# A change to a kernel

A Trainium2 kernel in raw Bass. Each change is traced through the code before it is run; then its result is given, and at the end why.

## The inputs

From the reference program:

~~~python
D_MODEL = 1024
BATCH = 1
SEQ = 256
DEPTH = 1
HEAD_DIM = 128
HEADS_PER_GROUP = 4
ATTN_GROUPS = ((128, 1), (512, 4), (2048, 16))
N_ATTN_GROUPS = len(ATTN_GROUPS)
ATTN_HEADS = HEADS_PER_GROUP * N_ATTN_GROUPS
ATTN_QK_WIDTH = ATTN_HEADS * HEAD_DIM
ATTN_OUT_WIDTH = HEADS_PER_GROUP * HEAD_DIM
BLOCK = 128
ROPE_THETA = 500000.0
ROPE_DIM = HEAD_DIM // 4
SSM_WIDTH = 512
SSM_GROUP = 16
SSM_GROUPS = SSM_WIDTH // SSM_GROUP
SSM_STATE = 64
DT_MIN = 0.001
DT_MAX = 0.1
D_FF = -(-8 * D_MODEL // (3 * 256)) * 256
PLE_DIM = 256
EPS = 1e-6
IN_WIDTH = 3 * ATTN_QK_WIDTH + SSM_WIDTH + 2 * D_MODEL
DEPTH_2 = 2
GRID_W = 64
CTX_LEN = 256
N_MIXERS = 4
Q_BLOCK = 128
ROPE_THETA_2 = 10000.0
NORM_EPS = 1e-6
CONV_WIDTH = 31
CONV_PAD = CONV_WIDTH // 2
GQA_HEADS = 16
GQA_KV_HEADS = 4
GQA_GROUP = GQA_HEADS // GQA_KV_HEADS
GQA_HEAD_DIM = D_MODEL // GQA_HEADS
POOL_WINDOWS = (2, 4, 8, 16)
POOL_GROUP = D_MODEL // len(POOL_WINDOWS)
MLA_HEADS = 16
MLA_NOPE = 64
MLA_V = 64
def setup_inputs(seed=0):
    out = dict(first_inputs(seed))
    for name, value in second_inputs(seed + 1).items():
        if name != "x":
            out[name + "_2"] = value
    return out
def setup_inputs(seed=0):
    import zlib
    import numpy as np
    out = dict(_drawn_inputs(seed))
    spreads = {}
    factors = {'g_mix': 3.822,
     'a_re': 8.0,
     'a_im': 3.353,
     'log_dt': 3.443,
     'b_re': 4.783,
     'b_im': 4.719,
     'c_re': 4.659,
     'c_im': 4.687,
     'ctx_2': 4.027,
     'norm1_g_2': 5.177,
     'conv_b_dw_2': 8.0,
     'conv_ln_g_2': 5.015,
     'conv_ln_b_2': 8.0,
     'gqa_q_norm_2': 8.0,
     'gqa_k_norm_2': 8.0}
    for name, (base, spread) in spreads.items():
        noise = np.random.default_rng([zlib.crc32(name.encode()), seed]).standard_normal(out[name].shape)
        drawn = base * np.exp(spread * noise) if base else spread * noise
        out[name] = __import__('jax').numpy.asarray(drawn.astype(out[name].dtype))
    for name, factor in factors.items():
        out[name] = (out[name] * factor).astype(out[name].dtype)
    return out
~~~

## The kernel

This version passes the check below. Parts that the changes do not touch are left out, as marked.

~~~python
from contextlib import ExitStack
import numpy as np
import concourse.bass as bass
from concourse import mybir
ALU = mybir.AluOpType
ACT = mybir.ActivationFunctionType
F32 = mybir.dt.float32
F32R = mybir.dt.float32r
I32 = mybir.dt.int32
AX_X = mybir.AxisListType.X
P = 128
TR = 8
D = 1024
KD = D // P
T1 = 256
# ... lines 16 to 22 left out
NCHUNK = 64
# ... lines 24 to 39 left out
PHASES = [("in", 28), ("glu", 4), ("attnproj", 2), ("out", 4), ("ffn", 22), ("down", 11), ("ple", 5),
          ("pw1", 8), ("pw2", 4), ("ff1a", 16), ("ff2a", 16), ("qkv", 6), ("wo", 4), ("ff1b", 16), ("ff2b", 16)]
# ... lines 42 to 55 left out
        self.least = l
def each_block(eng, phase, body, roll=True, first=0):
    b0, n = FIRST[phase], COUNT[phase]
    l = first
    while l < n:
        if roll and l >= 4 and (b0 + l) % 4 == 0 and n - l >= 8:
            quads = (n - l - 1) // 4
            with eng.Fori(0, quads) as i:
                for k in range(4):
                    body(Pos(b0 + l + k, l + k, i))
            l += 4 * quads
        else:
            body(Pos(b0 + l, l))
            l += 1
# ... lines 70 to 76 left out
MOD_ROW = [(0, 0), (0, 1), (0, 2), (0, 3), (0, 4), (0, 5), (1, 0), (1, 1), (1, 2), (1, 4), (1, 3), (1, 5)]
MOD_BANK = [2, 2, 6, 6, 6, 4, 0, 0, 0, 3, 2, 5]
TURN_BANK = [3, 3, 7, 7, 7, 5, 1, 1, 1, 7, 7, 6]
MOD_SUM = {0: 14336, 1: 18432, 6: 12288, 7: 14336, 8: 18432, 9: 18432}
MOD_COLLECT = [0, 1, 6, 7, 8, 9]
CONSTS = [("ident", 128), ("ones", 128), ("halves", 128), ("rotg", 128), ("invf", 1),
          ("gmix", 8), ("gffn", 8), ("gfinal", 8), ("convb", 8), ("lng", 8), ("lnb", 8), ("g1", 16), ("g2", 16),
          ("bmod", 96), ("qn", 1), ("kn", 1), ("dskip", 16), ("lr", 16), ("li", 16), ("ldt", 16), ("cc", 16)]
CW = sum(w for _, w in CONSTS)
def program(nc, I, out):
    ctx = ExitStack()
    with ctx:
        def sb(name, shape, dt=F32):
            return ctx.enter_context(nc.sbuf_tensor(name, shape, dt))
        def sem(name):
            return ctx.enter_context(nc.semaphore(name))
# ... lines 93 to 100 stand in the diff
        at = 0
        for name, w in CONSTS:
            C[name] = cst[:, at:at + w]
            at += w
        rope = sb("rope", [P, 2, T1])
        rstd = sb("rstd", [P, 512])
        sp = sb("sp", [P, 24, 16])
        mods = sb("mods", [P, 2, MODS, 2])
        amul = sb("amul", [P, 8, 2])
        scc = sb("scc", [P, 46])
        stat = sb("stat", [P, 64])
        A = sb("A", [P, 22016])
        def area(start, n):
            return A[:, start:start + n]
# ... lines 115 to 145 left out
        hid1 = area(0, DFF // P * T1)
# ... lines 147 to 150 left out
        hid = area(0, 32 * 512)
        rl = area(16384, 1024).rearrange("p (r w) -> p r w", r=2)
# ... lines 153 to 159 left out
        mr1 = sb("modraw1", [P, 3, 1024])
        mw1 = sb("modrow1", [P, 2, 256])
# ... lines 162 to 167 left out
        decay = sb("decay", [P, 256])
# ... lines 169 to 180 left out
        pb = [ctx.enter_context(nc.psum_tensor(f"bank{n}", [P, 512], F32)) for n in range(8)]
        landed = [sem(f"raw_landed{n}") for n in range(RAW)]
        whi_ready = sem("whi_ready")
        wlo_ready = sem("wlo_ready")
        block_done = sem("block_done")
        bank_done = sem("bank_done")
# ... lines 187 to 216 left out
        evac = {name: sem("evac_" + name) for name, _ in PHASES}
# ... lines 218 to 264 left out
        hlo_ready = sem("hidden_lo_ready")
# ... lines 266 to 283 left out
        fin_rstd = sem("final_rstd")
        fin_spread = sem("final_rstd_spread")
        fin_done = sem("final_norm_done")
        ctx_spread = sem("ctx_rstd_spread")
        lrstd_ready = sem("ln_rstd_ready")
        lspread_done = sem("ln_rstd_spread")
        cen_ready = sem("centred_ready")
        vsq_ready = sem("var_sq_ready")
        vsum_done = sem("var_sum_done")
        lstd_ready = sem("ln_std_ready")
        lnx_ready = sem("ln_scaled_ready")
        lns_ready = sem("ln_silu_ready")
        lny_ready = sem("ln_silu_product_ready")
        lnhi_ready = sem("ln_hi_ready")
# ... lines 298 to 303 stand in the diff
        gq_rs = sem("gq_reciprocals")
        gq_sp = sem("gq_spread")
        gq_n = sem("gq_normed")
        gq_cos = sem("gq_cosine_part")
        gq_rot = sem("gq_rotated")
        gq_ready = sem("gq_ready")
        block = ctx.enter_context(nc.Block())
        def cols(w, lo, n, kn=KD):
            return w.rearrange("(c p) m -> p c m", p=P)[:, 0:kn, bass.ds(lo, n)]
        def rows(w, k0):
            return w.rearrange("(c p) m -> p c m", p=P)[:, bass.ds(k0, 2), :]
        def in_col(l):
            if l < Q0:
                return 3 * QKW + 256 * l
# ... lines 318 to 320 left out
        def source(phase, p):
# ... lines 322 to 340 left out
            if phase in ("ff1a", "ff1b"):
                return cols(I["w_ff1"][int(phase == "ff1b")], 256 * l, 256)
            if phase in ("ff2a", "ff2b"):
                return rows(I["w_ff2"][int(phase == "ff2b")], 2 * l)
# ... lines 345 to 354 left out
        def _(sync):
            def load(phase, p):
                if p.least >= 4 or FIRST[phase] >= 4:
                    sync.wait_ge(wlo_ready, p.b - 3)
                src = source(phase, p)
                dst = raw[:, p.k, :].rearrange("p (c m) -> p c m", c=src.shape[1])
                sync.dma_start(dst, src).then_inc(landed[p.k], 16)
# ... lines 362 to 377 left out
            for name, _ in PHASES:
# ... lines 379 to 467 left out
                if name == "ff1b":
# ... lines 469 to 473 left out
                    each_block(sync, name, lambda p: load(name, p), first=8)
                    continue
                each_block(sync, name, lambda p: load(name, p))
            for u in range(4):
                sync.wait_ge(evac["ff2b"], 2 * (u + 1))
# ... lines 479 to 490 left out
        def ring(at, u):
            return area(at + 512 * (u % 4), 512).rearrange("p (a t) -> p a t", a=2)
        def flat(at, u):
            return area(at + 512 * (u % 4), 512)
# ... lines 495 to 503 left out
        def quad_sums(pe, out_, s, w, first, last):
            tiles = 128 // w
            for a in range(tiles):
                for q in range(4):
                    x0 = 4 * w * a + w * q
                    mm = pe.matmul(out_[32 * q:32 * q + 32, :], C["ones"][:, 0:32], s[:, x0:x0 + w],
                                   start=(first and a == 0), stop=(last and a == tiles - 1))
# ... lines 511 to 530 left out
        def hi_parts(act, r):
            for u in range(NU[r]):
                act.wait_ge(n_ready, NBASE[r] + u + 1)
                act.activation(ahi[:, 512 * u:512 * u + 512], flat(NB_AT[r], u), ACT.Copy).then_inc(nhi_ready, 1)
        def lo_part(eng, r, u):
            eng.wait_ge(nhi_ready, NBASE[r] + u + 1)
            eng.tensor_tensor(alo[:, 512 * u:512 * u + 512], flat(NB_AT[r], u),
                              ahi[:, 512 * u:512 * u + 512].bitcast(F32), ALU.subtract).then_inc(nlo_ready, 1)
        def modulated(act, r, layer, shift):
            for u in range(NU[r]):
                nb = ring(NB_AT[r], u)
                act.wait_ge(n_ready, NBASE[r] + u + 1)
                for a in range(2):
                    c, t = (u, a) if NU[r] == 8 else (2 * u + a, 0)
                    x0 = 512 * u + 256 * a
                    i = act.activation(ahi[:, x0:x0 + 256], nb[:, a, :], ACT.Identity,
                                       bias=mods[:, layer, 8 * shift + c, t:t + 1])
                i.then_inc(nhi_ready, 1)
        def wait_norm(pe, r, kc=None):
            n = NU[r] if kc is None else (kc // 2 + 1 if NU[r] == 4 else kc + 1)
            pe.wait_ge(nlo_ready, NBASE[r] + n)
# ... lines 552 to 555 left out
        def half(bank, m):
            return pb[bank][:, 256 * m:256 * m + 256]
# ... lines 558 to 565 left out
        def _(act):
            chain = [0]
            def link(ins):
                chain[0] += 1
                ins.then_inc(ach, 1)
                act.wait_ge(ach, chain[0])
            def hi(p_b, q, k):
                b, kk, qq = p_b + 2, (k + 2) % 4, q + (k + 2) // 4
                act.wait_ge(landed[kk], qq * 16 + 16)
                act.wait_ge(block_done, p_b + 1)
                act.activation(whi[:, k % 2, :], raw[:, kk, :], ACT.Copy).then_inc(whi_ready, 1)
            def ahead(p):
                if not (p.least + 2 >= COUNT[ph[0]] and ph[0] == PHASES[-1][0]):
                    hi(p.b, p.q, p.k)
            ph = ["in"]
# ... lines 581 to 585 left out
            for b in range(2):
                act.wait_ge(landed[b], 16)
                act.activation(whi[:, b, :], raw[:, b, :], ACT.Copy).then_inc(whi_ready, 1)
# ... lines 589 to 612 left out
            def attention_pt(n):
# ... lines 614 to 616 left out
                for kt in range(1 + n % 2):
                    c = act.activation(pt[:, 384 * kt:384 * kt + 384], pb[2 + kt][:, 0:384], ACT.Copy)
                c.then_inc(pt_ready, 1)
            def attention_out(n):
                c0 = 2048 + 256 * (n // 2) + 128 * (n % 2)
                act.wait_ge(o_done, n + 1)
                act.activation(ahi[:, c0:c0 + 128], pb[6][:, 0:128], ACT.Copy).then_inc(ohi_ready, 1)
# ... lines 624 to 631 left out
            def chunk_inputs(j):
                act.wait_ge(evac["in"], 2)
                u4 = ssm_u.rearrange("p (c j) k -> p c j k", c=4)
                for s in range(4):
                    act.activation(u4[32 * s:32 * s + 32, :, j, :],
                                   u_s[32 * j:32 * j + 32, :, :].rearrange("p c (k s) -> p c k s", s=4)[:, :, :, s],
                                   ACT.Copy).then_inc(u4_ready, 1)
            def wv_copies(c):
# ... lines 640 to 642 left out
                for s in range(2):
                    i = act.activation(wv[:, s, :, :], pb[2 + 2 * s][:, :].rearrange("p (j w) -> p j w", j=4), ACT.Copy)
# ... lines 645 to 653 left out
            def yhi(c):
                act.wait_ge(gelu_ready, 16 * (c // 2 + 1))
                act.activation(ahi[:, 3072 + 256 * c:3328 + 256 * c], u_s[:, c, :], ACT.Copy).then_inc(yhi_ready, 1)
            def mod_rows(n):
# ... lines 658 to 663 left out
                act.activation(mw1[:, n % 2, :], pb[MOD_BANK[n]][:, 0:256], ACT.Copy).then_inc(modrow_ready, 1)
            for l in range(28):
# ... lines 666 to 668 left out
                bank = pb[l % 2][:, :].rearrange("p (a t) -> p a t", a=2)
                act.wait_ge(block_done, p.b + 1)
                if l < Q0:
                    act.activation(u_s[:, 2 * l:2 * l + 2, :], bank, ACT.Copy).then_inc(evac["in"], 1)
                    if l == 1:
                        rotary_sines()
                elif l < K0:
                    act.activation(q_s[:, 2 * (l - Q0):2 * (l - Q0) + 2, :], bank, ACT.Copy).then_inc(evac["in"], 1)
                elif l < V0:
                    act.activation(k_s[:, 2 * (l - K0):2 * (l - K0) + 2, :], bank, ACT.Copy).then_inc(evac["in"], 1)
                elif l < GATE0:
                    act.activation(v_s[:, :, 256 * (l - V0):256 * (l - V0) + 256], bank, ACT.Copy)\
                       .then_inc(evac["in"], 1)
                else:
                    if l == GATE0:
                        act.wait_ge(y_done, NBATCH)
                    act.activation(gates[:, 2 * (l - GATE0):2 * (l - GATE0) + 2, :], bank, ACT.Tanh, scale=0.5)\
# ... lines 686 to 696 left out
            ph[0] = "glu"
            def after_glu(l):
                p = Pos(FIRST["glu"] + l, l)
                ahead(p)
                if l % 2:
                    act.wait_ge(block_done, p.b + 1)
# ... lines 703 to 711 left out
            def mix_hi(j):
                for n in (2 * j, 2 * j + 1):
                    act.wait_ge(mix_ready, n + 1)
                    act.activation(ahi[:, 512 * n:512 * n + 512], mix[:, 512 * n:512 * n + 512], ACT.Copy)\
                       .then_inc(mixhi_ready, 1)
            ph[0] = "attnproj"
# ... lines 718 to 721 left out
            ph[0] = "out"
            each_block(act, "out", but_last("out"))
# ... lines 724 to 727 left out
            ph[0] = "ffn"
            def act_ffn(p):
                ahead(p)
                if p.least % 2 == 0:
                    act.wait_ge(block_done, p.b + 1)
# ... lines 733 to 735 left out
            def hidden_hi(l, base, total, w, h, at, l_static):
# ... lines 737 to 739 left out
                if l_static + 2 >= 4:
                    act.wait_ge(block_done, base + l - 1)
                act.activation(ahi[:, at + w * s:at + w * s + w], h[:, bass.ds(w * (l + 2), w)], ACT.Copy)\
# ... lines 743 to 749 left out
            each_block(act, "ffn", act_ffn_last)
            ph[0] = "down"
# ... lines 752 to 757 left out
            each_block(act, "down", act_down, roll=False)
            act.wait_ge(p_landed, 16)
            act.activation(ahi[:, 3584:4096], pin, ACT.Copy).then_inc(phi_ready, 1)
            for u in range(4):
                act.wait_ge(evac["down"], u + 1)
                act.activation(ahi[:, 512 * u:512 * u + 512].rearrange("p (a t) -> p a t", a=2),
                               X[:, 0, 2 * u:2 * u + 2, :], ACT.Copy).then_inc(xhi_ready, 1)
            last_ahead("down")
            ph[0] = "ple"
            for l in range(5):
                p = Pos(FIRST["ple"] + l, l)
                but_last("ple")(p)
                act.wait_ge(block_done, p.b + 1)
                if l == 0:
                    for s in range(4):
                        c = act.activation(plep[:, 512 * s:512 * s + 512], pb[s][:, :], ACT.Copy)
# ... lines 774 to 792 left out
            ph[0] = "pw1"
# ... lines 794 to 798 left out
            def act_pw1(p):
# ... lines 800 to 803 left out
                if p.least % 2:
                    act.wait_ge(block_done, p.b + 1)
# ... lines 806 to 813 left out
            each_block(act, "pw1", act_pw1, roll=False)
# ... lines 815 to 822 left out
            for u in range(KD + 1):
# ... lines 824 to 826 left out
                    if u >= 4:
                        act.wait_ge(lny_ready, u - 3)
                    act.activation(csq[:, u % 4, :], cu, ACT.Sigmoid, scale=C["lng"][:, u:u + 1],
                                   bias=C["lnb"][:, u:u + 1])
                    act.activation(cu, cu, ACT.Identity, scale=C["lng"][:, u:u + 1], bias=C["lnb"][:, u:u + 1])\
                       .then_inc(lns_ready, 1)
                if u >= 1:
                    v = u - 1
                    act.wait_ge(lny_ready, v + 1)
                    act.activation(ahi[:, 512 * v:512 * v + 512], cacc[:, v, :, :].rearrange("p s t -> p (s t)"),
                                   ACT.Copy).then_inc(lnhi_ready, 1)
            mod_rows(4)
            ph[0] = "pw2"
            each_block(act, "pw2", but_last("pw2"))
# ... lines 841 to 859 stand in the diff
            modulated(act, 4, 0, 3)
            mod_rows(5)
            def up2(name, hbase, w, u_at):
                def body(p):
                    if p.least == COUNT[name] - 1:
                        for l in (-2, -1):
                            if w == 1024:
                                act.wait_ge(chunks_free, l + 3)
                            act.wait_ge(hid_sq, hbase + w // 512 * (l + 3))
                            hidden_hi(l, 0, 16, w, hid, u_at, l)
                    if name == "ff1a" and p.least in (6, 10, 14):
                        mod_rows(6 + (p.least - 6) // 4)
                    relus(p)
                    if name == "ff1b" and p.least == 0:
                        mod_rows(11)
                ph[0] = name
                each_block(act, name, body, roll=name != "ff1a")
            def down2(name, hbase, w, u_at):
                ph[0] = name
                base = FIRST[name]
                act.wait_ge(hid_sq, hbase + (32 if w == 1024 else 16))
                def body(p):
                    if p.least == 0:
                        act.wait_ge(block_done, base)
                    hidden_hi(p.l, base, 16, w, hid, u_at, p.least)
                    but_last(name)(p)
                each_block(act, name, body, roll=False)
# ... lines 887 to 903 left out
            ph[0] = "qkv"
            for l in range(6):
# ... lines 906 to 910 left out
                act.wait_ge(block_done, p.b + 1)
                if l == 0:
                    for m in range(2):
                        c = act.activation(kg[:, m, :], pb[m][:, :], ACT.Copy)
                elif l == 1:
                    for a in range(2):
                        c = act.activation(vg[:, 2 * a:2 * a + 2, :], pb[2 + a][:, :].rearrange("p (a w) -> p a w", a=2),
                                           ACT.Copy)
                else:
                    c = act.activation(qg[:, 2 * (l - 2):2 * (l - 2) + 2, :],
                                       pb[2 + l][:, :].rearrange("p (a t) -> p a t", a=2), ACT.Copy)
# ... lines 922 to 933 left out
            def gpt(i):
# ... lines 935 to 937 left out
                for s in range(1 if copied_on_dve(i) else 2):
                    act.activation(ptg[:, i % 2, 512 * s:512 * s + 512], pb[4 + s][:, :], ACT.Copy).then_inc(pt_ready, 1)
            def gout(c):
                act.wait_ge(o_done, TR + 2 * c + 2)
                act.activation(ahi[:, 256 * c:256 * c + 256], pb[6 + c % 2][:, 0:256], ACT.Copy).then_inc(ohi_ready, 1)
# ... lines 943 to 951 left out
            ph[0] = "wo"
            each_block(act, "wo", but_last("wo"))
# ... lines 954 to 957 left out
            up2("ff1b", 32, 512, 2048)
            down2("ff2b", 32, 512, 2048)
        @block.vector
        def _(dve):
            chain = [0]
            def link(ins):
                chain[0] += 1
                ins.then_inc(dch, 1)
                dve.wait_ge(dch, chain[0])
            def lo(p_b, k):
                dve.wait_ge(whi_ready, p_b + 3)
                dve.tensor_tensor(wlo[:, k % 2, :], raw[:, (k + 2) % 4, :], whi[:, k % 2, :].bitcast(F32),
                                  ALU.subtract).then_inc(wlo_ready, 1)
            ph = ["in"]
            def ahead(p):
                if not (p.least + 2 >= COUNT[ph[0]] and ph[0] == PHASES[-1][0]):
# ... lines 974 to 1014 left out
            def split_first(b):
                dve.wait_ge(whi_ready, b + 1)
                dve.tensor_tensor(wlo[:, b, :], raw[:, b, :], whi[:, b, :].bitcast(F32), ALU.subtract)\
                   .then_inc(wlo_ready, 1)
# ... lines 1019 to 1080 left out
            def output_powers(c, first, end):
                t_ = ca[c]
                for t in range(first, end):
# ... lines 1084 to 1129 left out
            def rotate(n):
# ... lines 1131 to 1133 left out
                cb = rope[0:32, 0, :].unsqueeze(1).broadcast_to([32, 2, T1])
                sbb = rope[0:32, 1, :].unsqueeze(1).broadcast_to([32, 2, T1])
# ... lines 1136 to 1163 left out
            def attention_lo(n):
                c0 = 2048 + 256 * (n // 2) + 128 * (n % 2)
                dve.wait_ge(ohi_ready, n + 1)
                dve.tensor_tensor(alo[:, c0:c0 + 128], pb[6][:, 0:128], ahi[:, c0:c0 + 128].bitcast(F32),
# ... lines 1168 to 1174 left out
            def store_mods(layer, turned, m0, n_m, bank):
# ... lines 1176 to 1178 left out
                for n in range(2):
                    i = dve.tensor_tensor(
                        mods[:, layer, 8 * m0:8 * (m0 + n_m), :].rearrange("p (a n) s -> p a n s", n=2)[:, :, n, :]
                        .rearrange("p (m g) s -> p m g s", m=n_m),
                        pb[bank][:, 256 + 16 * m0:256 + 16 * (m0 + n_m)]
# ... lines 1184 to 1200 left out
            ph[0] = "glu"
# ... lines 1202 to 1217 left out
            ph[0] = "attnproj"
            def mix_lo(j):
                dve.wait_ge(mixhi_ready, j + 1)
                dve.tensor_tensor(alo[:, 512 * j:512 * j + 512], mix[:, 512 * j:512 * j + 512],
                                  ahi[:, 512 * j:512 * j + 512].bitcast(F32), ALU.subtract).then_inc(mixlo_ready, 1)
            for l in range(2):
# ... lines 1224 to 1226 left out
                dve.wait_ge(block_done, p.b + 1)
# ... lines 1228 to 1235 left out
            ph[0] = "out"
            def wait_bank(name, u, count):
                if u < count - 1:
                    dve.wait_ge(bank_done, {"down": 0, "ff2a": 3, "ff2b": 10}[name] + u + 1)
                else:
                    dve.wait_ge(block_done, FIRST[name] + COUNT[name])
# ... lines 1242 to 1248 left out
            def add_to_x(name, p, bank):
                dve.wait_ge(block_done, p.b + 1)
                xu = X[:, 0, 2 * p.l:2 * p.l + 2, :]
                dve.tensor_tensor(xu, xu, bank[:, :].rearrange("p (a t) -> p a t", a=2), ALU.add)\
# ... lines 1253 to 1270 left out
            each_block(dve, "out", lambda p: add_to_x("out", p, pb[4 + p.l]))
            norm_gain(1, C["gffn"])
            last_ahead("out")
            ph[0] = "ffn"
            def dve_ffn(p):
# ... lines 1276 to 1282 left out
                dve.wait_ge(block_done, p.b + 1)
                dve.tensor_tensor(hid1[:, bass.ds(512 * p.h, 512)], tg1[:, r, :], pb[p.k][:, :], ALU.mult)\
# ... lines 1285 to 1287 left out
            each_block(dve, "ffn", dve_ffn, roll=False)
            ph[0] = "down"
# ... lines 1290 to 1293 left out
            each_block(dve, "down", dve_down, roll=False)
# ... lines 1295 to 1300 left out
            for u in range(4):
                dve.wait_ge(xhi_ready, u + 1)
                dve.tensor_tensor(alo[:, 512 * u:512 * u + 512].rearrange("p (a t) -> p a t", a=2),
                                  X[:, 0, 2 * u:2 * u + 2, :],
                                  ahi[:, 512 * u:512 * u + 512].bitcast(F32).rearrange("p (a t) -> p a t", a=2),
                                  ALU.subtract).then_inc(xlo_ready, 1)
            last_ahead("down")
            ph[0] = "ple"
# ... lines 1309 to 1354 left out
            def shifted_lo(r, u, layer, shift):
                nb = ring(NB_AT[r], u)
                dve.wait_ge(nhi_ready, NBASE[r] + u + 1)
                for a in range(2):
                    c, t = (u, a) if NU[r] == 8 else (2 * u + a, 0)
                    x0 = 512 * u + 256 * a
                    i = dve.scalar_tensor_tensor(alo[:, x0:x0 + 256], nb[:, a, :],
                                                 mods[:, layer, 8 * shift + c, t:t + 1],
                                                 ahi[:, x0:x0 + 256].bitcast(F32), ALU.add, ALU.subtract)
                i.then_inc(nlo_ready, 1)
            def norm_mod(r, layer, shift, g):
# ... lines 1366 to 1373 left out
                for u in range(NU[r] + 1):
                    if u < NU[r]:
# ... lines 1376 to 1378 left out
                        for a in range(2):
                            c, t = (u, a) if NU[r] == 8 else (2 * u + a, 0)
                            i = dve.scalar_tensor_tensor(nb[:, a, :], X[:, t, c, :], amul[:, c, t:t + 1],
                                                         rs[:, T1 * t:T1 * t + T1], ALU.mult, ALU.mult)
# ... lines 1383 to 1387 left out
            ph[0] = "pw1"
            added = [0]
            def taps_of(h, k0, k1):
                for k in range(k0, k1):
                    for m in range(2):
                        c = 2 * h + m
                        w = vtaps[:, VTAPS * c + k:VTAPS * c + k + 1]
                        src_ = stage[:, h % 2, m, :, VTAP0 + k:VTAP0 + k + T1]
# ... lines 1396 to 1407 left out
            def dve_pw1(p):
# ... lines 1409 to 1416 left out
                if p.least % 2:
# ... lines 1418 to 1426 left out
                    for m in range(2):
                        c = p.l - 1 + m
                        dve.wait_ge(sig_ready, 15 + c + 1)
                        dve.tensor_tensor(stage[:, h % 2, m, :, 15:15 + T1],
# ... lines 1431 to 1436 left out
            each_block(dve, "pw1", dve_pw1, roll=False)
# ... lines 1438 to 1453 left out
            for u in range(KD + 2):
# ... lines 1455 to 1462 left out
                if u >= 2:
                    v = u - 2
                    dve.wait_ge(lnhi_ready, v + 1)
                    dve.tensor_tensor(alo[:, 512 * v:512 * v + 512], cacc[:, v, :, :].rearrange("p s t -> p (s t)"),
                                      ahi[:, 512 * v:512 * v + 512].bitcast(F32), ALU.subtract).then_inc(lnlo_ready, 1)
            def gated_add(layer, gate, c, s, src):
                xs = X[:, s, c, :]
                return dve.scalar_tensor_tensor(xs, src, mods[:, layer, 8 * gate + c, s:s + 1], xs,
                                                ALU.mult, ALU.add)
            ph[0] = "pw2"
            for l in range(4):
                p = Pos(FIRST["pw2"] + l, l)
                dve.wait_ge(block_done, p.b + 1)
                if l == 2:
                    store_mods(0, 5, 4, 1, 7)
                for m in range(2):
                    for s in range(2):
                        i = gated_add(0, 2, 2 * l + m, s, pb[2 * p.k + m][:, 256 * s:256 * s + 256])
# ... lines 1481 to 1484 left out
            ph[0] = "ff1a"
# ... lines 1486 to 1495 left out
            each_block(dve, "ff1a", dve_ff1a, roll=False)
            ph[0] = "ff2a"
# ... lines 1498 to 1501 left out
            each_block(dve, "ff2a", dve_ff2a, roll=False)
            for c in range(8):
                wait_bank("ff2a", c, 8)
                for s in range(2):
                    i = gated_add(0, 5, c, s, pb[c][:, 256 * s:256 * s + 256])
# ... lines 1507 to 1509 left out
            ph[0] = "qkv"
# ... lines 1511 to 1520 left out
            def head_rotate(e):
# ... lines 1522 to 1524 left out
                sbb = gtab[:, 1, :].unsqueeze(1).broadcast_to([P, w // 256, T1])
                dve.wait_ge(gq_rot, e + 1)
                link(dve.tensor_tensor(b.rearrange("p (a t) -> p a t", t=T1),
                                       pb[UNIT_BANK[e]][:, 0:w].rearrange("p (a t) -> p a t", t=T1), sbb, ALU.mult))
# ... lines 1529 to 1562 left out
            def glo(c):
                dve.wait_ge(ohi_ready, TR + c + 1)
                dve.tensor_tensor(alo[:, 256 * c:256 * c + 256], pb[6 + c % 2][:, 0:256],
                                  ahi[:, 256 * c:256 * c + 256].bitcast(F32), ALU.subtract).then_inc(olo_ready, 1)
# ... lines 1567 to 1583 left out
                if i >= 5 and i % 2:
                    glo((i - 5) // 2)
                if i == GSTEPS + 1:
                    ahead(Pos(FIRST["qkv"] + 4, 4))
            ahead(Pos(FIRST["qkv"] + 5, 5))
            ph[0] = "wo"
            for l in range(4):
                p = Pos(FIRST["wo"] + l, l)
                dve.wait_ge(block_done, p.b + 1)
                for m in range(2):
                    i = gated_add(1, 2, 2 * l + m, 0, pb[l][:, 256 * m:256 * m + 256])
                i.then_inc(evac["wo"], 1)
                but_last("wo")(p)
            norm_mod(6, 1, 3, C["g2"][:, 8:16])
# ... lines 1598 to 1603 stand in the diff
            each_block(dve, "ff1b", dve_ff1b)
# ... lines 1605 to 1613 stand in the diff
            def link(ins):
                chain[0] += 1
                ins.then_inc(pch, 1)
                pool.wait_ge(pch, chain[0])
            pool.memset(tab[:, 0, :, 0:1], 1.0)
            pool.memset(h_s[:, :, :, 0:1], 0.0)
            for t in ca:
                for s in range(2):
                    i = pool.memset(t[:, s, :, 0:3, :], 0.0)
            i.then_inc(zero_ready, 1)
            link(pool.memset(tab[:, 1, :, 0:1], 0.0))
            for u in range(4):
                lo_part(pool, 0, u)
            pool.wait_ge(sin_out, 2)
# ... lines 1628 to 1718 left out
            for c in range(4):
                pool.wait_ge(yhi_ready, c + 1)
                pool.tensor_tensor(alo[:, 3072 + 256 * c:3328 + 256 * c], u_s[:, c, :],
                                   ahi[:, 3072 + 256 * c:3328 + 256 * c].bitcast(F32), ALU.subtract)\
# ... lines 1723 to 1727 left out
            def hidden_lo(n, first, end, w, h, at):
                for l in range(first, end):
                    s = l % 4
                    pool.wait_ge(hhi_ready, n + l + 1)
                    pool.tensor_tensor(alo[:, at + w * s:at + w * s + w], h[:, w * l:w * l + w],
                                       ahi[:, at + w * s:at + w * s + w].bitcast(F32), ALU.subtract)\
                        .then_inc(hlo_ready, 1)
            hidden_lo(0, 0, 11, 512, hid1, 2048)
            pool.wait_ge(phi_ready, 1)
            pool.tensor_tensor(alo[:, 3584:4096], pin, ahi[:, 3584:4096].bitcast(F32), ALU.subtract)\
                .then_inc(plo_ready, 1)
            pool.wait_ge(evac["ple"], 4)
            for r in range(2):
                pool.memset(stage[:, r, :, :, 0:15], 0.0)
                i = pool.memset(stage[:, r, :, :, 15 + T1:PADW], 0.0)
            i.then_inc(pad_ready, 1)
            def squares_of(n, first, end):
                with pool.Fori(first // 2, end // 2) as i:
                    for m in range(2):
                        pool.wait_ge(relu_ready, 2 * i + (n + m + 1))
                        pool.tensor_tensor(hid[:, bass.ds(1024 * i + 512 * m, 512)], rl[:, m, :], rl[:, m, :],
                                           ALU.mult).then_inc(hid_sq, 1)
            squares_of(0, 0, 30)
            hidden_lo(11, 0, 2, 1024, hid, 0)
            squares_of(0, 30, 32)
            hidden_lo(11, 2, 16, 1024, hid, 0)
            def cosine_part(e):
                n = UNITS[e]
                w = 512 if n < 4 else 256
                pool.wait_ge(gq_n, e + 1)
                if e >= 2:
                    pool.wait_ge(gq_ready, e - 1)
                pool.tensor_tensor(gt1[:, n % 2, 0:w].rearrange("p (a t) -> p a t", t=T1),
                                   area(512 * n, w).rearrange("p (a t) -> p a t", t=T1),
                                   gtab[:, 0, :].unsqueeze(1).broadcast_to([P, w // 256, T1]), ALU.mult)\
                    .then_inc(gq_cos, 1)
# ... lines 1764 to 1772 stand in the diff
            def three(out_, w_hi, w_lo, a_hi, a_lo, start, stop, **kw):
# ... lines 1774 to 1779 stand in the diff
            def feature_block(p, kn, outs, at, t, chunk_wait=None, free=False):
                pe.wait_ge(wlo_ready, p.b + 1)
                (wh, wl), w = tiles(p, kn)
                ms = range(w // P)
                for c, m in ([(c, m) for c in range(kn) for m in ms] if (chunk_wait or free) and t == 512 else
                             [(c, m) for m in ms for c in range(kn)]):
                    if chunk_wait and m == 0:
                        chunk_wait(c)
                    mm = three(outs(m), wh[:, c, P * m:P * m + P], wl[:, c, P * m:P * m + P],
                               ahi[:, at + t * c:at + t * c + t], alo[:, at + t * c:at + t * c + t],
                               c == 0, c == kn - 1)
                    if free and m == ms[-1] and c in (1, 3):
                        mm.then_inc(chunks_free, 1)
                mm.then_inc(block_done, 1)
            def token_block(p, t, na):
                pe.wait_ge(wlo_ready, p.b + 1)
                (wh, wl), _ = tiles(p, KD)
                for a in range(na):
                    for c in range(KD):
                        x0 = t * c + P * a
                        bank = pb[(p.l % 2 if na == 2 else 2 + a // 2)]
                        mm = three(bank[:, 256 * (a % 2):256 * (a % 2) + 256], ahi[:, x0:x0 + P], alo[:, x0:x0 + P],
                                   wh[:, c, :], wl[:, c, :], c == 0, c == KD - 1)
                mm.then_inc(block_done, 1)
            def row_block(p, at, t, last, bank0=0, tile_wait=None):
                pe.wait_ge(wlo_ready, p.b + 1)
                (wh, wl), _ = tiles(p, 2)
                s = at + 2 * t * (p.least % 4)
                per = 512 // t
                for c, m in ([(c, m) for m in range(8) for c in range(2)] if last else
# ... lines 1810 to 1813 left out
                    mm = three(o_, wh[:, c, P * m:P * m + P], wl[:, c, P * m:P * m + P],
                               ahi[:, s + t * c:s + t * c + t], alo[:, s + t * c:s + t * c + t],
                               p.least == 0 and c == 0 and m % per == 0, last and c == 1,
                               skip_group_check=True)
                    if last and c == 1 and m % per == per - 1 and m < 7:
                        mm.then_inc(bank_done, 1)
                mm.then_inc(block_done, 1)
# ... lines 1821 to 1830 left out
            def mod_pieces(first, n):
                for g in range(first, first + n):
                    mod_piece(g)
            def mod_collect(n):
                pe.wait_ge(modraw_used, KD * (n + 1))
                for s in range(2):
                    for q in range(4):
                        x0 = MOD_SUM[n] + D * s + 256 * q
                        mm = pe.matmul(pb[MOD_BANK[n]][32 * q:32 * q + 32, 0:256], pickrow[:, 1 - s:33 - s],
                                       area(x0, 256), start=(s == 0), stop=(s == 1))
                mm.then_inc(mod_summed, 1)
            def mod_turn(n):
                pe.wait_ge(modrow_ready, n + 1)
                pick = C["ident"].rearrange("p (g w) -> p g w", g=4)[:, :, 0:2]
                for h in range(2):
                    x0 = 256 + 16 * MOD_ROW[n][1] + 8 * h
                    mm = pe.matmul(pb[TURN_BANK[n]][:, x0:x0 + 8], mw1[:, n % 2, P * h:P * h + P], pick,
# ... lines 1848 to 1861 left out
            def ssm_bu(c):
# ... lines 1863 to 1867 left out
                for s in range(2):
                    for j in range(4):
                        x0 = 256 * s + NCHUNK * j
                        mm = pe.matmul(pb[5][:, x0:x0 + NCHUNK], wv[:, s, j, :], ssm_u[:, 4 * c + j, :],
# ... lines 1872 to 1914 left out
            def turn_probs(n):
# ... lines 1916 to 1918 left out
                for kt in range(1 + n % 2):
                    for g in range(NG):
                        x0 = 384 * kt + P * g
                        mm = pe.transpose(pb[2 + kt][:, P * g:P * g + P], pr[:, n % 2, x0:x0 + P], C["ident"])
# ... lines 1923 to 1944 left out
            for l in range(28):
# ... lines 1946 to 1948 left out
                if V0 <= l < GATE0:
                    token_block(p, T1, 2)
                else:
                    feature_block(p, KD, lambda m: half(l % 2, m), 0, T1,
# ... lines 1953 to 1965 left out
            for l in range(4):
# ... lines 1967 to 1975 left out
                feature_block(Pos(FIRST["glu"] + l, l), 4, lambda m: half(b0 + m // 2, m % 2), 3072, T1)
                attention(28 - ATT0 + l)
            pe.wait_ge(olo_ready, TR)
            for l in range(2):
                feature_block(Pos(FIRST["attnproj"] + l, l), 4, lambda m: half(4 + 2 * l + m // 2, m % 2), 2048, T1)
            for l in range(4):
                feature_block(Pos(FIRST["out"] + l, l), KD, lambda m: half(4 + l, m), 0, T1,
# ... lines 1983 to 1985 left out
            def pe_ffn(p):
                if p.least >= 4:
                    pe.wait_ge(evac["ffn"], 2 * p.h - 2)
                feature_block(p, KD, lambda m: half(p.k, m), 0, T1,
                              (lambda c: wait_norm(pe, 1, c)) if p.least == 0 else None)
            each_block(pe, "ffn", pe_ffn)
            for l in range(11):
                pe.wait_ge(hlo_ready, l + 1)
                row_block(Pos(FIRST["down"] + l, l), 2048, T1, l == 10, 4)
# ... lines 1995 to 2002 left out
            for l in range(5):
                p = Pos(FIRST["ple"] + l, l)
                if l == 0:
                    feature_block(p, 2, lambda m: half(m // 2, m % 2), 3584, T1)
                else:
                    feature_block(p, KD, lambda m: half(3 + l, m), 0, T1,
# ... lines 2009 to 2036 left out
            def convolve(c):
# ... lines 2038 to 2045 left out
                for g in range(TAP_GROUPS):
                    for q in range(4):
                        mm = pe.matmul(pb[4 + c % 2][32 * q:32 * q + 32, :], taps[:, c % 4, g, q, :],
                                       shifted[:, r, q, m, :, 4 * g:4 * g + T1], start=(g == 0),
# ... lines 2050 to 2098 left out
            def pe_ff1(p, one, r):
                if p.least >= 4:
                    pe.wait_ge(relu_ready, 32 + p.l - 3 if one else 2 * p.l - 6)
                feature_block(p, KD, (lambda m: half(p.k, m)) if one else (lambda m: pb[2 * p.k + m][:, :]), 0,
                              T1 if one else 512, (lambda c: wait_norm(pe, r, c)) if p.least == 0 else None,
                              not one and p.least == 15)
            def pe_ff1a(p):
# ... lines 2106 to 2111 left out
                pe_ff1(p, False, 4)
                n = 6 + (p.least - 5) // 4
                if p.least in (5, 9, 13):
                    pe.wait_ge(relu_ready, 2 * p.least)
# ... lines 2116 to 2118 left out
            each_block(pe, "ff1a", pe_ff1a, roll=False)
            pe.wait_ge(mod_ready, 7)
            def pe_ff2(p, name, n, at, t):
                pe.wait_ge(hlo_ready, n + 1 + p.l)
                row_block(p, at, t, p.least == COUNT[name] - 1, 0 if t == 512 else 4,
                          (lambda m: pe.wait_ge(relu_ready, 25 + m)) if t == 512 and p.least == 0 else None)
            each_block(pe, "ff2a", lambda p: pe_ff2(p, "ff2a", 11, 0, 512))
# ... lines 2126 to 2132 left out
            def head_sums(e):
                n = UNITS[e]
                pe.wait_ge(gq_sq, e + 1)
                for q in range(4):
                    x0 = 512 * n + P * q
                    mm = pe.matmul(pb[UNIT_BANK[e]][32 * q:32 * q + 32, 0:128], C["halves"][:, 48:80], gsq[:, x0:x0 + P],
# ... lines 2139 to 2155 left out
            for l in range(6):
# ... lines 2157 to 2166 left out
                else:
                    pe.wait_ge(wlo_ready, p.b + 1)
                    (wh, wl), _ = tiles(p, KD)
                    for m in range(2):
# ... lines 2171 to 2173 left out
                        for c in range(KD):
                            mm = three(half(2 + l, m), wh[:, c, P * m:P * m + P], wl[:, c, P * m:P * m + P],
                                       ahi[:, 512 * c:512 * c + 256], alo[:, 512 * c:512 * c + 256],
                                       c == 0, c == KD - 1)
                    mm.then_inc(block_done, 1)
# ... lines 2179 to 2193 left out
            def gturn(i):
# ... lines 2195 to 2197 left out
                for b in range(2):
                    for kt in range(4):
                        x0 = 256 * (kt % 2) + P * b
                        mm = pe.transpose(pb[4 + kt // 2][:, x0:x0 + P], pg[:, i % 3, b, P * kt:P * kt + P],
# ... lines 2202 to 2229 left out
                    pe.wait_ge(gq_ready, 5)
                if 0 <= i - 2 < GSTEPS:
                    gturn(i - 2)
                if i == 5:
                    pe.wait_ge(gq_ready, 6)
                if i >= 3:
                    gweigh(i - 3)
            pe.wait_ge(olo_ready, TR + 8)
            for l in range(4):
                feature_block(Pos(FIRST["wo"] + l, l), KD, lambda m: half(l, m), 0, T1)
            mod_pieces(88, 4)
            sums(pe, 6)
            spread(pe, 6)
            mod_pieces(92, 4)
# ... lines 2244 to 2253 stand in the diff
    f = np.float32
    rot = np.zeros((P, P), f)
    for m in range(P):
        rot[m + 16 if m % 32 < 16 else m - 16, m] = -1 if m % 32 < 16 else 1
    halves = np.zeros((P, P), f)
    halves[:64, :64] = halves[64:, 64:] = 1
    invf = np.zeros((P, 1), f)
    invf[:32, 0] = np.tile(f(500000.0) ** (-np.arange(16, dtype=f) * f(2.0) / f(32)), 2)
    t = np.arange(T1)
    inv = f(10000.0) ** (-np.arange(16, dtype=f) / f(16))
    row, col = (t // 64).astype(f)[:, None] * inv, (t % 64).astype(f)[:, None] * inv
    ang = np.concatenate([row, row, col, col] * 2, axis=1).T
    gtab = np.stack([np.cos(ang), np.sin(ang)], axis=1).astype(f)
# ... lines 2267 to 2275 left out
def kernel(**a):
# ... lines 2277 to 2295 left out
    consts = np.concatenate([parts[name] for name, _ in CONSTS], axis=1)
# ... lines 2297 to 2319 left out
    arrays = dict(
        x=tokens(a["x"][0]), ctx=tokens(a["ctx_2"][0]), p=tokens(a["p"][0, 0]).reshape(P, 512), consts=consts,
        bs=bs, ct=ct, pos=np.broadcast_to(a["positions"], (32, T1)), gtab=gtab, masks=masks,
# ... lines 2323 to 2334 left out
    out = nc.dram_tensor("out_t", (P, KD, T1), F32, kind="ExternalOutput").ap()
# ... lines 2336 to 2338 left out
    return np.ascontiguousarray(got.transpose(2, 1, 0)).reshape(1, T1, D)
~~~

## The check

Each version is built for the chip and then run in the instruction-level simulator with its race detector on. The run must end, and the outputs must be finite and agree with the reference within bounds. A version can fail by a data race, a semaphore race, a deadlock, NaN or inf, wrong values, a read of memory that it has not written, or a refusal by the build. The simulator fills memory that was never written with NaN and refuses most reads of bytes that still belong to an earlier tile. The race detector takes semaphore waits and drains, with what follows from them, as order. Queue order serves between TensorE's matmuls and transposes, except in the row-tile case below; on another engine it does not order a compute instruction's write after an earlier compute instruction's read, whatever the distance. It also counts as data races, when nothing orders them, two engines on one PSUM bank and 32-partition quadrant, reads included; two matmuls from different row tiles of one tiling mode into one bank and quadrant; and two Pool instructions in which different Q7 cores both read or both write the same 16 partitions, the cores being counted from each operand's start partition. A wait on an engine's compute instruction covers its earlier compute instructions. Most reads of SBUF or PSUM bytes last written under another tensor's name are refused, padding included.

## Change 1, to the kernel above

~~~diff
--- before.py
+++ after.py
@@ -93,8 +93,8 @@
         raw = sb("raw", [P, RAW, BLK])
         whi = sb("whi", [P, 2, BLK], F32R)
         wlo = sb("wlo", [P, 2, BLK], F32R)
-        ahi = sb("ahi", [P, 4096], F32R)
-        alo = sb("alo", [P, 4096], F32R)
+        apair = sb("apair", [P, 2, 4096], F32R)
+        ahi, alo = apair[:, 0, :], apair[:, 1, :]
         X = sb("X", [P, 2, KD, T1])
         cst = sb("cst", [P, CW])
         C = {}
@@ -298,6 +298,7 @@
         lnlo_ready = sem("ln_lo_ready")
         relu_ready = sem("relu_ready")
         hid_sq = sem("hidden_ready")
+        half_out = sem("upper_half_of_bank_out")
         gq_sq = sem("gq_squares")
         gq_ms = sem("gq_sums")
         gq_std = sem("gq_std")
@@ -841,19 +842,18 @@
             def relus(p):
                 ahead(p)
                 act.wait_ge(block_done, p.b + 1)
-                one = ph[0] == "ff1b"
-                for m in range(1 if one else 2):
-                    if one:
-                        n, w = p.l, 32 + p.l
-                        par, src = (p.least % 2), pb[p.k]
-                        first = p.least < 2
-                    else:
-                        n, w = p.l * 2 + m, p.l * 2 + m
-                        par, src = m, pb[2 * p.k + m]
-                        first = p.least < 1
-                    if not first:
-                        act.wait_ge(hid_sq, w - 1)
-                    act.activation(rl[:, par, :], src[:, :], ACT.Relu).then_inc(relu_ready, 1)
+                if ph[0] == "ff1b":
+                    if p.least >= 2:
+                        act.wait_ge(hid_sq, 32 + p.l - 1)
+                    for m in range(2):
+                        i = act.activation(rl[:, p.least % 2, T1 * m:T1 * m + T1],
+                                           pb[2 * (p.k % 2) + m][:, T1:2 * T1], ACT.Copy)
+                    i.then_inc(half_out, 1)
+                    return
+                for m in range(2):
+                    if p.least >= 1:
+                        act.wait_ge(hid_sq, p.l * 2 + m - 1)
+                    act.activation(rl[:, m, :], pb[2 * p.k + m][:, :], ACT.Relu).then_inc(relu_ready, 1)
             squares(act, 4, lambda u: [(evac["pw2"], u + 1)])
             std(act, 4)
             last_ahead("pw2")
@@ -1598,6 +1598,13 @@
             last_ahead("wo")
             ph[0] = "ff1b"
             def dve_ff1b(p):
+                dve.wait_ge(half_out, p.least + 1)
+                for m in range(2):
+                    half = rl[:, p.least % 2, T1 * m:T1 * m + T1]
+                    i = dve.tensor_tensor(half, pb[2 * (p.k % 2) + m][:, 0:T1], half, ALU.add)
+                link(i)
+                dve.scalar_tensor_tensor(hid[:, bass.ds(512 * p.l, 512)], rl[:, p.least % 2, :], 0.0, rl[:, p.least % 2, :],
+                                         ALU.max, ALU.mult).then_inc(hid_sq, 1)
                 ahead(p)
                 if p.least == 2:
                     store_mods(1, 12, 5, 1, 6)
@@ -1605,9 +1612,9 @@
             ph[0] = "ff2b"
             each_block(dve, "ff2b", ahead)
             for c in range(8):
-                if c % 2 == 0:
-                    wait_bank("ff2b", c // 2, 4)
-                gated_add(1, 5, c, 0, pb[4 + c // 2][:, 256 * (c % 2):256 * (c % 2) + 256]).then_inc(evac["ff2b"], 1)
+                wait_bank("ff2b", c, 8)
+                link(gated_add(1, 5, c, 0, pb[c][:, T1:2 * T1]))
+                gated_add(1, 5, c, 0, pb[c][:, 0:T1]).then_inc(evac["ff2b"], 1)
         @block.gpsimd
         def _(pool):
             chain = [0]
@@ -1764,9 +1771,7 @@
             pool.wait_ge(gtab_landed, 16)
             for e in range(6):
                 cosine_part(e)
-            squares_of(32, 0, 14)
             hidden_lo(27, 0, 2, 512, hid, 2048)
-            squares_of(32, 14, 16)
             hidden_lo(27, 2, 16, 512, hid, 2048)
         @block.tensor
         def _(pe):
@@ -1774,6 +1779,31 @@
                 pe.matmul(out_, w_hi, a_hi, start=start, stop=False, **kw)
                 pe.matmul(out_, w_hi, a_lo, start=False, stop=False, **kw)
                 return pe.matmul(out_, w_lo, a_hi, start=False, stop=stop, **kw)
+            def joined(bank, w_hi, w_lo, x0, start, stop):
+                pe.matmul(bank[:, :].rearrange("p (a t) -> p a t", a=2), w_hi, apair[:, :, x0:x0 + T1],
+                          start=start, stop=False, skip_group_check=True)
+                return pe.matmul(bank[:, 0:T1], w_lo, ahi[:, x0:x0 + T1], start=False, stop=stop, skip_group_check=True)
+            def joined_feature_block(p, chunk_wait):
+                pe.wait_ge(wlo_ready, p.b + 1)
+                (wh, wl), w = tiles(p, KD)
+                for m in range(2):
+                    for c in range(KD):
+                        if chunk_wait and m == 0:
+                            chunk_wait(c)
+                        mm = joined(pb[2 * (p.k % 2) + m], wh[:, c, P * m:P * m + P], wl[:, c, P * m:P * m + P],
+                                    T1 * c, c == 0, c == KD - 1)
+                mm.then_inc(block_done, 1)
+            def joined_row_block(p, at, last):
+                pe.wait_ge(wlo_ready, p.b + 1)
+                (wh, wl), _ = tiles(p, 2)
+                s = at + 2 * T1 * (p.least % 4)
+                for c, m in ([(c, m) for m in range(8) for c in range(2)] if last else
+                             [(c, m) for c in range(2) for m in range(8)]):
+                    mm = joined(pb[m], wh[:, c, P * m:P * m + P], wl[:, c, P * m:P * m + P], s + T1 * c,
+                                p.least == 0 and c == 0, last and c == 1)
+                    if last and c == 1 and m < 7:
+                        mm.then_inc(bank_done, 1)
+                mm.then_inc(block_done, 1)
             def tiles(p, kn):
                 w = BLK // kn
                 return (t[:, p.k % 2, :].rearrange("p (c m) -> p c m", c=kn) for t in (whi, wlo)), w
@@ -2244,10 +2274,17 @@
             def pe_ff1b(p):
                 if p.least == 1:
                     mod_turn(11)
-                pe_ff1(p, True, 6)
+                if p.least >= 2:
+                    pe.wait_ge(relu_ready, 32 + p.l - 1)
+                joined_feature_block(p, (lambda c: wait_norm(pe, 6, c)) if p.least == 0 else None)
             each_block(pe, "ff1b", pe_ff1b)
             pe.wait_ge(mod_ready, 9)
-            each_block(pe, "ff2b", lambda p: pe_ff2(p, "ff2b", 27, 2048, 256))
+            def pe_ff2b(p):
+                pe.wait_ge(hlo_ready, 28 + p.l)
+                if p.least == 0:
+                    pe.wait_ge(relu_ready, 48)
+                joined_row_block(p, 2048, p.least == 15)
+            each_block(pe, "ff2b", pe_ff2b)
 def chunked(v, n=KD):
     return np.asarray(v).reshape(n, P).T
 def constants():
~~~

### Trace

1. The diff by hunk.
 - Allocation: `ahi` and `alo` become the halves of one F32R tensor `apair` [P, 2, 4096].
 - A new semaphore `half_out`.
 - ACT `relus`: in "ff1b" it copies columns 256..511 of banks `2 * (p.k % 2) + m` into `rl`, increments `half_out`, and returns. The other phase keeps Relu and `relu_ready`.
 - DVE `dve_ff1b`: waits for `half_out`, adds columns 0..255 into `rl`, links, then writes `hid` and increments `hid_sq`.
 - DVE ff2b tail: two gated adds per bank, for eight banks.
 - Pool: both `squares_of(32, ...)` calls are removed.
 - PE helpers: `joined`, `joined_feature_block`, `joined_row_block`.
 - PE phases: `pe_ff1b` waits for `relu_ready`, 32 + l - 1 from l = 2; `pe_ff2b` waits for `relu_ready` 48.

2. The allocation. Two tensors of 4096 F32R elements become one of 8192, so the bytes do not grow. `ahi[:, x:y]` still steps one `apair` row in dim 0 and runs contiguously inside it. Old uses take flat slices of these two names, which remain valid. Writes through `ahi` and `alo` are writes under the one name `apair`, and the joined read uses that name too.

3. The joined matmul. The moving operand `apair[:, :, x0:x0 + T1]` is 2 × 256 = 512 elements with a step of 4096 between the halves. The output is one bank of 512 fp32, which fits the limit in the Trainium skill's page "PSUM — Partial Sum Buffer". Columns 0..255 get w_hi·a_hi and columns 256..511 get w_hi·a_lo; the second matmul adds w_lo·a_hi to columns 0..255. Both halves are opened by the same `start` matmul, so its clearing of the bank hurts no second group. The sum of the halves is the old triple product.

4. Placement of blocks. The counts before "ff1b" add up as 28+4+2+4+22+11+5+8+4+16+16+6+4 = 130. For l = 0, b = 130 and k = 2, so k % 2 = 0 and the banks are 0, 1. For l = 1, k = 3 and the banks are 2, 3. For l = 2, k = 0 and the banks are 0, 1 again. A wait must hold PE at l = 2 until block 0 is evacuated. The line is `pe.wait_ge(relu_ready, 32 + p.l - 1)`, which is 33.

5. First trip, l = 0. PE runs without the `relu_ready` wait and raises `block_done` to 131. ACT waits for that, makes two copies into `rl[:, 0]`, and `i.then_inc(half_out, 1)` gives 1. DVE waits for `half_out` 1. Each add has one PSUM input and one SBUF input, allowed by the skill. `link(i)` increments `dch` and waits for it, which covers both adds on DVE. The `scalar_tensor_tensor` then computes max(x, 0)·x, the squared relu, and `hid_sq` goes from 32 to 33. ACT and DVE touch banks 0 and 1 one after the other, ordered by `half_out`.

6. Is `rl[:, 0]` free at l = 0? Under the name `rl`, its previous readers are Pool's squares of ff1a. `down2` for ff2a made ACT wait for `hid_sq` 32 before this, which covers them. That reuse is ordered.

7. Second trip, l = 1. PE turns mod 11 after `modrow_ready` 12, which ACT's `mod_rows(11)` supplies at l = 0; that copy does not depend on block 1. PE fills banks 2 and 3, ACT copies into `rl[:, 1]`, `half_out` reaches 2 and `hid_sq` reaches 34. Nothing blocks up to here.

8. Third trip, l = 2. PE waits for `relu_ready` >= 33. Who raises it? ACT's only printed increment is `act.activation(rl[:, m, :], pb[2 * p.k + m][:, :], ACT.Relu).then_inc(relu_ready, 1)`, reached after the `if ph[0] == "ff1b"` branch has returned for this phase. In ff1a it runs 16 × 2 = 32 times. The ff1b branch increments `half_out`; DVE increments `dch` through `link(i)` and `hid_sq` through the last instruction. None is `relu_ready`.

9. Could a left-out line add the missing count? The passing code settles the number: the old ff1b wait `32 + p.l - 3` and Pool's `2 * i + (n + m + 1)` with n = 32 both treat ff1a's 32 as everything before ff1b, and ff1b's own increment as number 33 onward. That increment stood in the removed `relus` lines. `dve_ff1b` and the new ACT branch show no replacement. The value stays at 32.

10. What else can move? ACT at l = 2 waits for `block_done` 133, which needs PE's block 2. DVE at l = 2 waits for `half_out` 3, which needs ACT. Pool's `hidden_lo(27, ...)` waits for `hhi_ready`, which ACT supplies only later. Sync's loads wait for `wlo_ready`, produced by DVE's `ahead`, which stops too. PE's 33 depends on no one still able to run, so every engine halts. The later wait for 48 in `pe_ff2b` would be equally unreachable.

11. The rolled part, for completeness. Rolling starts where (130 + l) % 4 == 0 with l >= 4, so at l = 6, with quads = (16 - 6 - 1) // 4 = 2. In it `p.least` is static: `dve.wait_ge(half_out, p.least + 1)` asks for 7 on both trips, although the second handles l = 10 and needs 11. DVE could then read the bank and `rl` too early. That is a race, but it lies beyond l = 2 and execution never reaches it.

12. The tail. Bank c gets two linked gated adds. `wait_bank("ff2b", c, 8)` expects `bank_done` 10 + c + 1. ff2b now signals seven banks, and the offset 10 is 3 + 7 from the earlier phases, so it agrees. The last bank uses `block_done`. This closes, though it too lies after the halt.

13. Weighing. The stuck wait at ff1b l = 2 is certain on every schedule: 33 is asked of a semaphore that ends at 32. The rolled `half_out` wait is real but later. No printed operand up to that point looks refused by the build. The forecast is a hang in ff1b with PE on `relu_ready`.

Verdict before the run: it deadlocks (chance of passing: 2 in 100).

### Result

The version deadlocked.

~~~text
DeadlockException: Deadlock detected!
simulate(): machine quiescent with 30 timeline(s) still parked — deadlock:
  core 0 I-12826: parked on SemWait { wait: SyncWait { sync_type: semaphore, id: 244, ant_name: Some("relu_ready"), wait_mode: sem_ge_imm, wait_value: Some(33), wait_reg: None }, receive_overhead_ns: 12 }
  core 0 I-2047: parked on SemWait { wait: SyncWait { sync_type: semaphore, id: 106, ant_name: Some("block_done"), wait_mode: sem_ge_imm, wait_value: Some(133), wait_reg: None }, receive_overhead_ns: 8 }
  core 0 I-4174: parked on SemWait { wait: SyncWait { sync_type: semaphore, id: 246, ant_name: Some("upper_half_of_bank_out"), wait_mode: sem_ge_imm, wait_value: Some(3), wait_reg: None }, receive_overhead_ns: 7 }
[cut]
~~~

## Trying a fix

Step 8: relu_ready stays 32, so 33 parks PE, hence 133 and 3; the message is cut. `hid_sq` follows both bank readers; the wait for 48 needs it too. Step 11's static `half_out` count, and `link`'s static `dch` count, which it missed, need an unrolled DVE loop.

~~~diff
--- before.py
+++ after.py
@@ -1609,5 +1609,5 @@
                 if p.least == 2:
                     store_mods(1, 12, 5, 1, 6)
-            each_block(dve, "ff1b", dve_ff1b)
+            each_block(dve, "ff1b", dve_ff1b, roll=False)
             ph[0] = "ff2b"
             each_block(dve, "ff2b", ahead)
@@ -2276,5 +2276,5 @@
                     mod_turn(11)
                 if p.least >= 2:
-                    pe.wait_ge(relu_ready, 32 + p.l - 1)
+                    pe.wait_ge(hid_sq, 32 + p.l - 1)
                 joined_feature_block(p, (lambda c: wait_norm(pe, 6, c)) if p.least == 0 else None)
             each_block(pe, "ff1b", pe_ff1b)
@@ -2283,5 +2283,5 @@
                 pe.wait_ge(hlo_ready, 28 + p.l)
                 if p.least == 0:
-                    pe.wait_ge(relu_ready, 48)
+                    pe.wait_ge(hid_sq, 48)
                 joined_row_block(p, 2048, p.least == 15)
             each_block(pe, "ff2b", pe_ff2b)
~~~

At l, `hid_sq` 32 + l - 1 is raised by the evacuation of block l - 2, the last user of the two banks. Unrolled, DVE gives each block its own `half_out` and `dch` counts, so the tail's links count right as well. What remains is the group whose upper columns get no `stop`, and left-out users of banks 0 and 1 around the last norm. Both seem less likely than a pass. Chance of passing: 77 in 100.

The patched version passed the check.

The run confirms that the patch cures the deadlock and that the missing `stop` on the upper columns is accepted; the patched version was not run on a chip. No part of the change is given up; only the rolled form of DVE's "ff1b" loop goes. Both waits on `hid_sq` and `roll=False` ran together, so none is proven alone. The forecast's left-out users of banks 0 and 1 brought no failure. The try says that the static counts need an unrolled loop, but by the code unrolling is not the only way: a wait on `p.l + 1` would mend `half_out` in the rolled loop, and a semaphore of its own with a count from `p.l` would replace `link`; neither was run.

## Why change 1 failed

A wait must have enough increments behind it; the rule comes from the code, and the deadlock confirms it. In the kernel before the change, ff1b's own Relu raised `relu_ready` from 33 on, and Pool's squares waited for those increments; the change removed them and left PE's waits on `relu_ready`. A chip would hang too: the Trainium skill's page "Debugging Trainium Hangs" lists unsatisfiable semaphore waits as a cause.

Besides the `half_out` race of step 11, the code holds another fault, which no run reached. `link` counts in Python while the body is built, but a rolled body runs again with the same wait value. DVE's loop rolls l = 6 to 13 as two trips of four bodies, so `dch` gets eight increments where `chain[0]` counts four. On the second trip each wait is already met, and the multiply is not ordered after the adds. In the tail `dch` is still four ahead, so `link(gated_add(...))` no longer orders the two adds into `X`. Unrolled, every `link` has its own count.

The trace in hindsight. The forecast was right. Step 8 decided it, with step 9 fixing the count at 32 and step 10 showing that no engine can go on. Step 6 rests on the call of `down2` for ff2a, which is left out. Step 11's `half_out` race is real by the code, though not run; the patched version keeps `p.least + 1` and passes `roll=False`, which makes `p.least` equal to l. Steps 11 and 12 miss `link`'s fixed count: in the failing version the tail of step 12 would not have closed, because its links wait for values that `dch` has passed. The result also bears out step 13 on the build, since the kernel reached simulation.

To carry over. When a change removes increments of a semaphore or moves them to another one, recount the increments left on the old semaphore and compare them with every remaining wait, including waits in the next phase. In a rolled loop, check that a wait value which has to grow from trip to trip uses the running index and not the static one, and that no helper such as `link` counts in Python while the body repeats.
